# A change to a kernel

A Trainium2 kernel in Tile for eight cores. Each change is traced through the code before it is run; then its result is given, and at the end why.

## The inputs

From the reference program:

~~~python
D_MODEL = 1024
BATCH = 1
SEQ = 512
DEPTH = 2
N_MIXERS = 2
N_META = 16
N_HEADS = 8
HEAD_DIM = D_MODEL // (2 * N_HEADS)
V_DIM = 2 * HEAD_DIM
CONV_WIDTH = 3
CONV_GROUPS = 8
D_FF = 4 * D_MODEL
Q_BLOCK = 128
RMS_EPS = 1e-6
N_ATTN_LAYERS = (DEPTH + 1) // 2
N_CONV_LAYERS = DEPTH // 2
DEPTH_2 = 1
CHUNK = 64
D_MIX = D_MODEL
D_POOL = D_MIX // 2
POOL_WINDOWS = (2, 4, 8, 16)
N_POOL_GROUPS = len(POOL_WINDOWS)
POOL_GROUP = D_POOL // N_POOL_GROUPS
D_RWKV = D_MIX - D_POOL
RWKV_HEAD = 64
N_RWKV_HEADS = D_RWKV // RWKV_HEAD
DECAY_LORA = 64
AAA_LORA = 64
D_SHIFT = 3 * D_RWKV + DECAY_LORA + AAA_LORA
D_IN = 2 * D_POOL + D_SHIFT + D_RWKV
NORM_EPS = 1e-6
GN_EPS = 64e-5
_drawn_inputs = setup_float32
def setup_float32(seed=0):
    out = dict(first_inputs(seed))
    for name, value in second_inputs(seed + 1).items():
        if name != "x":
            out[name + "_2"] = value
    return out
def setup_float32(seed=0):
    import zlib
    import numpy as np
    out = dict(_drawn_inputs(seed))
    spreads = {}
    factors = {'pool_scale_2': 7.931,
     'a0_2': 6.386,
     'k_k_2': 21.71,
     'k_a_2': 3.415,
     'gn_gain_2': 6.109,
     'gn_bias_2': 28.195}
    for name, (base, spread) in spreads.items():
        noise = np.random.default_rng([zlib.crc32(name.encode()), seed]).standard_normal(out[name].shape)
        drawn = base * np.exp(spread * noise) if base else spread * noise
        out[name] = __import__('jax').numpy.asarray(drawn.astype(out[name].dtype))
    for name, factor in factors.items():
        out[name] = (out[name] * factor).astype(out[name].dtype)
    return out
def setup_inputs():
    return {k: jnp.asarray(v).astype(jnp.bfloat16) for k, v in setup_float32(0).items()}
~~~

## The kernel

This version passes the check below. Parts that the changes do not touch are left out, as marked.

~~~python
import math
import concourse.bass as bass
from concourse import mybir
from concourse.masks import make_identity
BF = mybir.dt.bfloat16
F32 = mybir.dt.float32
U8 = mybir.dt.uint8
AF = mybir.ActivationFunctionType
OP = mybir.AluOpType
AXL = mybir.AxisListType
GROUPS = [list(range(8))]
EPS = 1e-6
GN_EPS = 64e-5
CDEC = math.exp(-0.5)
_ALL = ("core_a", "core_b", "hbm")
def input_shard_spec():
    return {
        "w_up": (None, None, _ALL),
        "w_down": (None, _ALL, None),
    }
def kernel(tc, ins, outs):
    nc = tc.nc
    V, S, G, T, SY = nc.vector, nc.scalar, nc.gpsimd, nc.tensor, nc.sync
    pid = nc.partition_id()
    def after(bi, dep):
        tc.add_manual_dep(bi.ins, dep.ins.name, mybir.DependencyInfo(mybir.DependencyClass.Sync, mybir.DependencyReason.DATA), reason="load gate")
    def bc(ap, shape, axis):
        return ap.unsqueeze(axis).to_broadcast(shape)
    S.preload_act_table_set("natural_log_exp_and_others")
    def nosync(bi, dep):
        tc.add_manual_dep(bi.ins, dep.ins.name, mybir.DependencyInfo(mybir.DependencyClass.NoSync, mybir.DependencyReason.DATA), reason="order")
    def rsq(out, in_, eps, scale=1.0, tmp=None, bias2=None):
        tmp = out if tmp is None else tmp
        n = out.shape[0]
        a = S.activation(out=tmp, in_=in_, func=AF.Ln, bias=eps[0:n], scale=scale)
        if bias2 is None:
            b = S.activation(out=out, in_=tmp, func=AF.Exp, scale=-0.5)
        else:
            b = S.activation(out=out, in_=tmp, func=AF.Exp, scale=-0.5, bias=bias2[0:n])
        return a, b
    with tc.sbuf_pool(name="wts", bufs=1) as W, tc.sbuf_pool(name="per", bufs=1) as P, tc.sbuf_pool(name="rot", bufs=2) as R2:
        win_cm = tc.sbuf_pool(name="win", bufs=1)
        WI = win_cm.__enter__()
        w_in1 = WI.tile([128, 8, 3072], BF, name="w_in1")
        warm = P.tile([128, 128], BF, name="warm")
        V.memset(warm[:], 0.0)
        xt = P.tile([128, 4, 1024], BF, name="xt", tag="ev")
        xts = [xt[:, t, :] for t in range(4)]
        for t in range(4):
            SY.dma_start(out=xts[t], in_=ins["x"][0, t * 128:(t + 1) * 128, :])
        xm = P.tile([16, 1024], BF, name="xm")
        S.dma_start(out=xm[:], in_=ins["meta_tokens"][:, :])
        wq = P.tile([128, 8, 3, 128], BF, name="wq", tag="dcv")
        for j in range(3):
            SY.dma_start(out=wq[:, :, j, :], in_=ins["w_in"][0, :, bass.ds(pid * 128 + j * 1024, 128)].rearrange("(k p) c -> p k c", p=128))
        vrow = P.tile([128, 128], BF, name="vrow")
        G.memset(vrow[:], 0.0)
        vrow2 = P.tile([128, 128], BF, name="vrow2")
        G.memset(vrow2[:], 0.0)
        S.dma_start(out=vrow[0:64, :], in_=ins["norm_g"].rearrange("l j (k p) -> (l j k) p", p=128))
        S.dma_start(out=vrow[104:105, :], in_=ins["subln_g"][:, :])
        lv = P.tile([128, 256], BF, name="lv")
        S.dma_start(out=lv[:], in_=ins["lambda_params"][0].rearrange("a b -> (a b)").partition_broadcast(128))
        def late_vectors(mm):
            after(SY.dma_start(out=vrow2[80:104, :], in_=ins["conv_w"][0].rearrange("j (k p) -> (j k) p", p=128)), mm)
            after(SY.dma_start(out=vrow2[64:72, :], in_=ins["norm_gain_2"][0].rearrange("(k p) -> k p", p=128)), mm)
            after(SY.dma_start(out=vrow2[72:80, :], in_=ins["final_gain_2"].rearrange("(k p) -> k p", p=128)), mm)
            mu = ins["shift_mu_2"][0]
            after(SY.dma_start(out=vrow2[105:106, :].rearrange("o (a b) -> o a b", a=2), in_=mu[0:1024].rearrange("(a b) -> a b", a=2)[:, bass.ds(pid * 64, 64)].unsqueeze(0)), mm)
            after(SY.dma_start(out=vrow2[106:107, 0:64], in_=mu[bass.ds(pid * 64 + 1024, 64)].unsqueeze(0)), mm)
            after(SY.dma_start(out=vrow2[107:108, :], in_=mu[1536:1664].unsqueeze(0)), mm)
            for i, nm in enumerate(["w0_2", "a0_2", "k_k_2", "k_a_2", "r_k_2", "gn_gain_2", "gn_bias_2"]):
                if nm == "r_k_2":
                    src = ins[nm][0].rearrange("h n -> (h n)")[bass.ds(pid * 64, 64)]
                else:
                    src = ins[nm][0, bass.ds(pid * 64, 64)]
                after(SY.dma_start(out=vrow2[108 + i:109 + i, :].rearrange("o (a b) -> o a b", a=2), in_=src.unsqueeze(0).to_broadcast([2, 64]).unsqueeze(0)), mm)
            after(SY.dma_start(out=vrow2[115:116, 0:64], in_=ins["pool_scale_2"][0, bass.ds(pid * 64, 64)].unsqueeze(0)), mm)
        epsc = P.tile([128, 4], F32, name="epsc")
        G.memset(epsc[:, 0:1], EPS)
        G.memset(epsc[:, 1:2], GN_EPS)
        G.memset(epsc[:, 2:3], 10 * math.log(2.0))
        G.memset(epsc[:, 3:4], 0.0)
        eps1, epsg, ln10, zero1 = epsc[:, 0:1], epsc[:, 1:2], epsc[:, 2:3], epsc[:, 3:4]
        ident = P.tile([128, 128], BF, name="ident")
        make_identity(nc, ident[:])
        onesD = P.tile([128, 128], BF, name="onesD")
        G.memset(onesD[:], 1.0 / 1024)
        ones128 = P.tile([128, 128], BF, name="ones128")
        G.memset(ones128[:], 1.0 / 128)
        slt = P.tile([128, 8], F32, name="slt")
        for h in range(8):
            G.memset(slt[:, h:h + 1], 8.0 * 2.0 ** -(h + 1))
        slope = P.tile([128, 1], F32, name="slope")
        V.tensor_copy(slope[:], slt[:, bass.ds(pid, 1)])
        bt_i = P.tile([128, 528], F32, name="bt_i", tag="part0")
        G.iota(bt_i[:], pattern=[[1, 528]], base=-400, channel_multiplier=-1, allow_small_or_imprecise_dtypes=True)
        bt = P.tile([128, 528], F32, name="bt", tag="part1")
        hold = []
        bti = V.tensor_scalar(out=bt[:], in0=bt_i[:], scalar1=slope[:], scalar2=None, op0=OP.mult)
        B8 = P.tile([128, 528], F32, name="B8", tag="part2")
        G.affine_select(out=B8[:], in_=bt[:], compare_op=OP.is_ge, fill=-1e30, base=400, pattern=[[-1, 528]], channel_multiplier=1)
        B8m = P.tile([2, 16], F32, name="B8m")
        bmi = P.tile([2, 16], F32, name="bmi")
        G.iota(bmi[:], pattern=[[1, 16]], base=-14, channel_multiplier=-1, allow_small_or_imprecise_dtypes=True)
        bmt = P.tile([2, 16], F32, name="bmt")
        bmti = V.tensor_scalar(out=bmt[:], in0=bmi[:], scalar1=slope[0:2], scalar2=None, op0=OP.mult)
        lastm = G.affine_select(out=B8m[:], in_=bmt[:], compare_op=OP.is_ge, fill=-1e30, base=14, pattern=[[-1, 16]], channel_multiplier=1)
        def load_sq(src, name, **kw):
            w = W.tile([128, 8, 1024], BF, name=name, tag="wo", bufs=2)
            return w
        hres = P.tile([128, 8, 66], F32, name="hres")
        halo = nc.dram_tensor("halo_rows", [8, 2, 1024], BF)
        nosync(G.dma_start(out=halo[0], in_=ins["meta_tokens"][14:16, :]), lastm)
        nosync(G.dma_start(out=halo[1:8], in_=ins["x"][0, 0:448, :].rearrange("(j t) d -> j t d", t=64)[:, 62:64, :]), lastm)
        xo = P.tile([66, 1024], BF, name="xo", tag="maT")
        nosync(G.dma_start(out=xo[2:66, :], in_=ins["x"][0, bass.ds(pid * 64, 64), :]), lastm)
        G.dma_start(out=xo[0:2, :], in_=halo[bass.ds(pid, 1)].rearrange("o t d -> (o t) d"))
        w_out0 = W.tile([128, 8, 1024], BF, name="w_out0", tag="wo", bufs=2)
        SY.dma_start(out=w_out0[:], in_=ins["w_out"][0].rearrange("(k p) c -> p k c", p=128))
        wup0 = W.tile([128, 8, 512], BF, name="wup0", tag="wup")
        SY.dma_start(out=wup0[:], in_=ins["w_up"][0].rearrange("(k p) c -> p k c", p=128))
        wdn0 = W.tile([128, 4, 1024], BF, name="wdn0", tag="wdn")
        SY.dma_start(out=wdn0[:], in_=ins["w_down"][0].rearrange("(k p) c -> p k c", p=128))
        for q in range(3):
            SY.dma_start(out=w_in1[:, q, :], in_=ins["w_in"][1, q * 128:(q + 1) * 128, :])
        hT = P.tile([128, 8, 528], BF, name="hT", tag="rec")
        QK = P.tile([128, 2, 528], BF, name="QK", tag="part3")
        Vt = [P.tile([128, 128], BF, name=f"Vt{t}") for t in range(4)]
        Vm = P.tile([16, 128], BF, name="Vm")
        ob = P.tile([128, 8, 66], BF, name="ob")
        oall = P.tile([128, 8, 66], BF, name="oall")
        vec = P.tile([128, 128], F32, name="vec")
        gs = P.tile([128, 1], F32, name="gs")
        psA_cm = tc.psum_pool(name="psA", bufs=1)
        PS = psA_cm.__enter__()
        def pst(shape=(128, 512), dt=F32, tag="A", bufs=3, name=None):
            return PS.tile(list(shape), dt, name=name or "pst", tag=tag, bufs=bufs)
        pwm = pst()
        def ballast(n, dep=None):
            for _ in range(n):
                mm = T.matmul(pwm[:, 0:128], warm[:], warm[:], start=True, stop=True)
                if dep is not None:
                    nosync(mm, dep)
        ballast(50)
        pv = pst(dt=BF, shape=(128, 128))
        pvt = T.transpose(pv[:], vrow[:], ident[:])
        vcopy = V.tensor_copy(vec[:], pv[:])
        gsi = V.tensor_scalar(out=gs[:], in0=vec[:, 104:105], scalar1=0.8, scalar2=None, op0=OP.mult)
        ballast(32, pvt)
        ss = P.tile([128, 5], F32, name="ss")
        V.memset(ss[:], 1024.0)
        rs = P.tile([128, 5], F32, name="rs")
        dgs = {}
        for lo, hi, work in ((0, 2, ((0, 0), (1, 1))), (2, 5, ((2, 1), (4, 0), (3, 0)))):
            for t, on_v in work:
                x, n = (xm, 16) if t == 4 else (xts[t], 128)
                if on_v:
                    junkv = R2.tile([128, 1024], BF, name="junkv")
                    V.tensor_tensor_reduce(out=junkv[0:n], in0=x[0:n, :], in1=x[0:n, :], scale=1.0, scalar=0.0, op0=OP.mult, op1=OP.add, accum_out=ss[0:n, t:t + 1])
                else:
                    junk = R2.tile([128, 1024], BF, name="junk")
                    sq_ = S.activation(out=junk[0:n], in_=x[0:n, :], func=AF.Square, accum_out=ss[0:n, t:t + 1])
            if lo == 2:
                nosync(sq_, rs_exp)
            rs_exp = rsq(rs[:, lo:hi], ss[:, lo:hi], eps1, scale=1.0 / 1024)[1]
            for t in range(lo, hi):
                dg = P.tile([128, 128], BF, name=f"dg{t}")
                lastdg = V.tensor_scalar(out=dg[:], in0=ident[:], scalar1=rs[:, t:t + 1], scalar2=None, op0=OP.mult)
                dgs[t] = dg
                if t >= 2:
                    hold.append(lastdg)
        lvv = lv[:].rearrange("p (a b n) -> p a b n", a=2, b=2)
        lpr = P.tile([128, 2, 64], F32, name="lpr")
        hold += [bti, bmti, gsi]
        l0 = V.tensor_tensor(out=lpr[:], in0=lvv[:, :, 0, :], in1=lvv[:, :, 1, :], op=OP.mult)
        nosync(l0, lastdg)
        lsum = P.tile([128, 2], F32, name="lsum")
        V.tensor_reduce(out=lsum[:], in_=lpr[:], axis=AXL.X, op=OP.add)
        lex = P.tile([128, 2], F32, name="lex")
        S.activation(out=lex[:], in_=lsum[:], func=AF.Exp)
        nlam = P.tile([128, 1], F32, name="nlam")
        V.tensor_scalar(out=nlam[:], in0=lex[:, 1:2], scalar1=lex[:, 0:1], scalar2=-0.2, op0=OP.subtract, op1=OP.add)
        def stageA(x, n, col0, t):
            dg = dgs[t]
            for q in range(2):
                pt = pst()
                for kk in range(4):
                    k = 4 * q + kk
                    T.matmul(pt[:, kk * n:(kk + 1) * n], x[0:n, k * 128:(k + 1) * 128], dg[0:n, 0:n], start=True, stop=True)
                if q == 0:
                    evac = V.tensor_tensor(out=hT[:, 4 * q:4 * q + 4, col0:col0 + n], in0=pt[:, 0:4 * n].rearrange("p (k n) -> p k n", k=4),
                                    in1=bc(vec[:, 4 * q:4 * q + 4], [128, 4, n], 2), op=OP.mult)
                    if t == 0:
                        for bi in hold:
                            nosync(bi, evac)
                else:
                    for kk in range(4):
                        S.activation(out=hT[:, 4 + kk, col0:col0 + n], in_=pt[:, kk * n:(kk + 1) * n], func=AF.Copy, scale=vec[:, 4 + kk:5 + kk])
            if t == 0:
                ballast(10)
            pq = pst()
            for j in range(2):
                for k in range(8):
                    T.matmul(pq[:, j * n:(j + 1) * n], wq[:, k, j, :], hT[:, k, col0:col0 + n], start=(k == 0), stop=(k == 7))
# ... lines 206 to 209 left out
        def attend(i):
# ... lines 211 to 214 left out
            sums = R2.tile([128, 2], F32, name="sums")
            nmx = R2.tile([128, 2], F32, name="nmx")
            ps, ds = [], []
            for c in range(2):
                sp = pst(tag="S", bufs=2, name="sp")
                qc, kc = QK[64 * c:64 * c + 64, 0, q0:q0 + nq], QK[64 * c:64 * c + 64, 1]
                tn = R2.tile([128, 528], F32, name="tn")
                acc = nmx[0:nq, c:c + 1]
                if i == 3:
                    spm = pst(name="spm")
                    nmm = R2.tile([128, 1], F32, name="nmm")
# ... lines 226 to 236 left out
                p = R2.tile([128, 528], BF, name=f"p{c}")
                S.activation(out=p[0:nq, 0:16 + nk], in_=tn[0:nq, 0:16 + nk], func=AF.Exp, bias=nmx[0:nq, c:c + 1], scale=-1.0, accum_out=sums[0:nq, c:c + 1])
                ps.append(p)
                rr = R2.tile([128, 1], F32, name=f"rr{c}")
                V.reciprocal(rr[0:nq], sums[0:nq, c:c + 1])
                dd = R2.tile([128, 128], BF, name=f"d{c}")
# ... lines 243 to 251 left out
            am = R2.tile([16, 128], BF, name="am")
            V.tensor_copy(am[:, 0:nq], po[0:16, 256:256 + nq])
            nb = nk // 128
            if nb:
                aT = R2.tile([128, 512], BF, name="aT")
# ... lines 257 to 266 left out
            sq = R2.tile([128, 128], BF, name="sqo")
            S.activation(out=sq[:, 0:nq], in_=po[:, 0:nq], func=AF.Square)
            T.matmul(po[:, 128:128 + nq], ones128[:], sq[:, 0:nq], start=True, stop=True)
            rsd = R2.tile([128, 128], F32, name="rsd")
# ... lines 271 to 280 left out
        def tile_qkv(t):
            pq = stageA(xts[t], 128, 16 + 128 * t, t)
            V.tensor_copy(Vt[t][:], pq[:, 256:384])
# ... lines 284 to 290 left out
        for q in range(2):
# ... lines 292 to 297 left out
            V.tensor_copy(hres[:, 4 * q:4 * q + 4, :], pr[:, 0:264].rearrange("p (k n) -> p k n", k=4))
        def exchange(dst, src, **kw):
            with tc.collective(replica_groups=GROUPS, shared_outs=[dst], sems=1) as cc:
                (recv,) = cc.sems
                inc = cc.remote_dma_broadcast_einops(dst, src, remote_sem=recv, **kw)
                cc.wait_inc(recv, inc, acquire=[dst])
        exchange(oall[:], ob[:], rearrange="R p S f -> S p R f")
        psA_cm.__exit__(None, None, None)
        PS_cm = tc.psum_pool(name="psB", bufs=1)
        PS = PS_cm.__enter__()
        def ps1(name="b", dt=F32, w=512):
            return PS.tile([128, w], dt, name=name, tag="B", bufs=8)
        M_ = P
        def stat_rstd(sq, n):
            st = ps1("st")
            for k in range(8):
                T.matmul(st[:, 0:n], onesD[:], sq[:, k, 0:n], start=(k == 0), stop=(k == 7))
            rstd = R2.tile([128, 66], F32, name="rstd")
            rsq(rstd[:, 0:n], st[:, 0:n], eps1)
            return rstd
        def post_norm(mps, gcol, n, o):
            sq = R2.tile([128, 8, 66], BF, name="sq")
            mg = R2.tile([128, 8, 66], F32, name="mg")
            for q in range(2):
                S.activation(out=sq[:, 4 * q:4 * q + 4, 0:n], in_=mps[q], func=AF.Square)
                V.tensor_tensor(out=mg[:, 4 * q:4 * q + 4, 0:n], in0=mps[q], in1=bc(vec[:, gcol + 4 * q:gcol + 4 * q + 4], [128, 4, n], 2), op=OP.mult)
            rstd = stat_rstd(sq, n)
            V.tensor_tensor(out=mg[:, :, 0:n], in0=mg[:, :, 0:n], in1=bc(rstd[:, 0:n], [128, 8, n], 1), op=OP.mult)
            V.tensor_tensor(out=hres[:, :, o:o + n], in0=hres[:, :, o:o + n], in1=mg[:, :, 0:n], op=OP.add)
        def pre_norm(gcol, n, o, out):
            sq = R2.tile([128, 8, 66], BF, name="sq")
            hg = R2.tile([128, 8, 66], F32, name="hg")
            S.activation(out=sq[:, :, 0:n], in_=hres[:, :, o:o + n], func=AF.Square)
            V.tensor_tensor(out=hg[:, :, 0:n], in0=hres[:, :, o:o + n], in1=bc(vec[:, gcol:gcol + 8], [128, 8, n], 2), op=OP.mult)
            rstd = stat_rstd(sq, n)
            V.tensor_tensor(out=out, in0=hg[:, :, 0:n], in1=bc(rstd[:, 0:n], [128, 8, n], 1), op=OP.mult)
        def proj(w, rhs, n, hook=None):
            mps = []
            for q in range(2):
                pm = ps1("pm")
                for kk in range(4):
                    c = 4 * q + kk
                    for k in range(8):
                        mm = T.matmul(pm[:, kk * n:(kk + 1) * n], w[:, k, c * 128:(c + 1) * 128], rhs(k), start=(k == 0), stop=(k == 7))
                        if hook is not None and c == 0 and k == 0:
                            hook(mm)
                mps.append(pm[:, 0:4 * n].rearrange("p (k n) -> p k n", k=4))
            return mps
        def mlp(wup, wdn, gpre, gpost, n, o, l, hooks, hook2):
            hb = R2.tile([128, 8, n], BF, name=f"hb{l}", bufs=1)
            pre_norm(gpre, n, o, hb[:])
            ev = P.tile([128, 8, 8, n], BF, name=f"ev{l}", tag="ev")
            exchange(ev[:], hb[:], repeat="R p a f -> S p R a f")
            aT = P.tile([128, 4, 2, 4 * n], BF, name=f"aT{l}", tag="maT")
            for j in range(4):
                for hf in range(2):
                    pu = ps1("pu")
                    for k in range(8):
                        mm = T.matmul(pu[:, 0:4 * n], wup[:, k, j * 128:(j + 1) * 128], ev[:, 4 * hf:4 * hf + 4, k, :], start=(k == 0), stop=(k == 7))
                    if j == 0 and hf == 0:
                        hooks(mm)
                    ru = R2.tile([128, 4 * n], BF, name="ru")
                    S.activation(out=ru[:], in_=pu[:, 0:4 * n], func=AF.Relu)
                    V.tensor_tensor(out=aT[:, j, hf, :], in0=ru[:], in1=ru[:], op=OP.mult)
            rec = P.tile([128, 4, 8, 2, n], BF, name=f"rec{l}", tag="rec")
            parts = [P.tile([128, 8, 2, n], BF, name=f"part{l}{g}", tag=f"part{g}") for g in range(4)]
            with tc.collective(replica_groups=GROUPS, shared_outs=[rec[:]], sems=4) as cc:
                for g in range(4):
                    for c in range(2):
                        for hf in range(2):
# ... lines 368 to 375 left out
                            else:
                                S.copy(out=dst, in_=src)
                    inc = cc.remote_dma_broadcast_einops(rec[:, g], parts[g][:], remote_sem=cc.sems[g], rearrange="R p S c f -> S p R c f")
                    cc.wait_inc(cc.sems[g], inc, acquire=[rec[:, g]])
            mps = []
            for q in range(2):
# ... lines 382 to 390 left out
        w_out1 = W.tile([128, 8, 1024], BF, name="w_out1", tag="wo", bufs=2)
        def load_win(lo, hi, mm):
            for q in range(lo, hi):
                after(SY.dma_start(out=w_in1[:, q, :], in_=ins["w_in"][1, q * 128:(q + 1) * 128, :]), mm)
        wz = W.tile([128, 8, 576], BF, name="wz")
        lw = P.tile([128, 64], BF, name="lw")
        pw = P.tile([128, 64], BF, name="pw")
        later = {}
        def load_wz(lo, hi, mm):
            wi = ins["w_in_2"][0].rearrange("(k p) c -> p k c", p=128)
            for (c0, wd, off) in ((256, 128, 2560), (0, 64, pid * 64 + 1024), (64, 64, pid * 64 + 1536),
                                  (128, 64, pid * 64 + 2048), (192, 64, pid * 64 + 2688),
                                  (384, 128, (pid // 2) * 128), (512, 64, pid * 64 + 512))[lo:hi]:
                src = wi[:, :, off:off + wd] if isinstance(off, int) else wi[:, :, bass.ds(off, wd)]
                after(SY.dma_start(out=wz[:, :, c0:c0 + wd], in_=src), mm)
        def hook_a(mm):
            later["mm"] = mm
            load_win(6, 8, mm)
            late_vectors(mm)
        def hook_b(mm):
            after(SY.dma_start(out=w_out1[:], in_=ins["w_out"][1].rearrange("(k p) c -> p k c", p=128)), mm)
            later["wup"] = W.tile([128, 8, 512], BF, name="wup1", tag="wup")
            later["wdn"] = W.tile([128, 4, 1024], BF, name="wdn1", tag="wdn")
            after(SY.dma_start(out=later["wup"][:], in_=ins["w_up"][1].rearrange("(k p) c -> p k c", p=128)), mm)
            after(SY.dma_start(out=later["wdn"][:], in_=ins["w_down"][1].rearrange("(k p) c -> p k c", p=128)), mm)
# ... lines 416 to 422 left out
        def gate(bi):
            after(bi, later["mm"])
        def cmask(name, dt=BF):
            t = P.tile([128, 128], dt, name=name)
            return t
        bones = P.tile([128, 128], BF, name="bones")
# ... lines 429 to 431 left out
        b64 = P.tile([128, 128], BF, name="b64")
        gate(G.tensor_scalar(out=b64[:], in0=bones[:], scalar1=1.0 / 64, scalar2=None, op0=OP.mult))
        cent = P.tile([128, 128], BF, name="cent")
        G.tensor_tensor(out=cent[:], in0=ident[:], in1=b64[:], op=OP.subtract)
        rkm = P.tile([128, 128], BF, name="rkm")
        gate(G.tensor_scalar(out=rkm[:], in0=bones[:], scalar1=vec[:, 112:113], scalar2=None, op0=OP.mult))
        I32 = mybir.dt.int32
        pi = R2.tile([128, 64], I32, name="pi")
        gate(G.iota(pi[:], pattern=[[0, 64]], base=0, channel_multiplier=1))
        V.tensor_scalar(out=pi[:], in0=pi[:], scalar1=63, scalar2=None, op0=OP.bitwise_and)
        fi = R2.tile([128, 64], I32, name="fi")
        gate(G.iota(fi[:], pattern=[[1, 64]], base=0, channel_multiplier=0))
        xi = R2.tile([128, 64], I32, name="xi")
        V.tensor_tensor(out=xi[:], in0=pi[:], in1=fi[:], op=OP.bitwise_xor)
        mk = P.tile([128, 5, 64], BF, name="mk")
        for j, op in enumerate((OP.is_gt, OP.is_lt, OP.is_le, OP.is_lt, OP.is_le)):
            V.tensor_tensor(out=mk[:, j, :], in0=pi[:], in1=fi[:], op=op)
        i64 = P.tile([128, 64], BF, name="i64")
        V.tensor_tensor(out=i64[:], in0=pi[:], in1=fi[:], op=OP.is_equal)
        lmask = []
        for lb in range(6):
            ybm = R2.tile([128, 64], I32, name="ybm")
            V.tensor_scalar(out=ybm[:], in0=xi[:], scalar1=lb, scalar2=None, op0=OP.logical_shift_right)
            lm = P.tile([128, 4, 2, 64], U8, name=f"lm{lb}")
# ... lines 456 to 459 left out
        smask = P.tile([128, 256], F32, name="smask")
        gate(G.memset(smask[:], 1.0))
        gate(G.memset(smask[:].rearrange("p (c t) -> p c t", t=64)[:, :, 0:1], 0.0))
        ptab = P.tile([128, 8, 5], F32, name="ptab")
# ... lines 464 to 468 left out
        pcol = P.tile([128, 5], F32, name="pcol")
        V.tensor_copy(pcol[:], ptab[:, bass.ds(pid, 1), :].rearrange("p o c -> p (o c)"))
        cnt = P.tile([128, 16], F32, name="cnt")
        gate(G.iota(cnt[:], pattern=[[1, 16]], base=1, channel_multiplier=0, allow_small_or_imprecise_dtypes=True))
        rcnt = P.tile([128, 17], F32, name="rcnt")
# ... lines 474 to 476 left out
        v2 = P.tile([128, 8], F32, name="v2")
# ... lines 478 to 481 left out
        hc = P.tile([128, 8, 66], BF, name="hc")
        pre_norm(32, 66, 0, hc[:])
        wup1, wdn1 = later["wup"], later["wdn"]
        w2 = W.tile([128, 8, 1024], BF, name="w2", tag="wo", bufs=2)
        def load_w2(hh, mm):
            after(SY.dma_start(out=w2[64 * hh:64 * hh + 64], in_=ins["w_out_2"][0, 512 * hh:512 * hh + 512, :].rearrange("(r p) c -> p r c", p=64)), mm)
        def hook_d(mm):
            load_wz(0, 7, mm)
            after(SY.dma_start(out=lw[0:64, :], in_=ins["w_up_2"][0, :, bass.ds(pid * 64, 64)]), mm)
            after(SY.dma_start(out=lw[64:128, :], in_=ins["a_up_2"][0, :, bass.ds(pid * 64, 64)]), mm)
            after(SY.dma_start(out=pw[:], in_=ins["pool_w_2"][0, bass.ds(pid // 2, 1), :, bass.ds((pid % 2) * 64, 64)].rearrange("o c d -> (o c) d")), mm)
        dcv = P.tile([128, 24, 128], BF, name="dcv")
        for jk in range(24):
            G.tensor_scalar(out=dcv[:, jk, :], in0=ident[:], scalar1=vec[:, 80 + jk:81 + jk], scalar2=None, op0=OP.mult)
        by = P.tile([128, 8, 64], BF, name="by")
        for q in range(2):
# ... lines 498 to 505 left out
            cs = R2.tile([128, 4, 66], BF, name="cs")
            S.copy(out=cs[:], in_=pcs[0])
            cu = R2.tile([128, 4, 66], BF, name="cu")
            V.tensor_tensor(out=cu[:], in0=pcs[1], in1=cs[:], op=OP.mult)
            bs = R2.tile([128, 4, 64], BF, name="bs")
# ... lines 511 to 521 left out
        X = P.tile([128, 4, 2, 64], BF, name="X")
        G.tensor_copy(X[:].rearrange("p a b t -> p (a b) t"), i64[:].unsqueeze(1).to_broadcast([128, 8, 64]))
        late_cm = tc.sbuf_pool(name="late", bufs=1, reuse_waits="tile")
        LT = late_cm.__enter__()
        h5 = LT.tile([128, 8, 64], BF, name="h5")
        pre_norm(64, 64, 2, h5[:])
        ev = P.tile([128, 8, 8, 64], BF, name="ev2", tag="ev")
        exchange(ev[:], h5[:], repeat="R p a f -> S p R a f")
        def zmm(c0, m):
            pz = ps1("pz")
            for k in range(8):
                later["zmm"] = T.matmul(pz[0:m, :], wz[:, k, c0:c0 + m], ev[:, :, k, :], start=(k == 0), stop=(k == 7))
            return pz
        def shifted(pz, idx):
            zs = R2.tile([128, 513], BF, name="zs")
            G.memset(zs[:, 0:1], 0.0)
            S.activation(out=zs[:, 1:513], in_=pz[:], func=AF.Copy, scale=vec[:, 105 + idx:106 + idx])
            return zs
        def chunked(ap, hh):
            return ap.rearrange("p (s two t) -> p s two t", two=2, t=64)[:, :, hh, :]
        def shift_split(pz, zs, idx, dsts):
            for (dst, row) in dsts:
                for hh in range(2):
                    V.scalar_tensor_tensor(out=dst[64 * hh:64 * hh + 64].rearrange("p (s t) -> p s t", t=64), in0=chunked(pz[row:row + 64, :], hh), scalar=v2[row:row + 64, idx:idx + 1],
                                           in1=chunked(zs[row:row + 64, 0:512], hh), op0=OP.mult, op1=OP.add)
        def lt(shape, dt, name):
            return LT.tile(shape, dt, name=name)
# ... lines 549 to 556 left out
        tanhs.append(S.activation(out=sh3[0:64, :], in_=sh3[0:64, :], func=AF.Tanh))
# ... lines 558 to 565 left out
        tanhs.append(S.activation(out=thw[:], in_=plw[:, 0:256], func=AF.Tanh, scale=0.5, bias=v2[:, 3:4]))
        tha = lt([128, 256], F32, "tha")
        tanhs.append(S.activation(out=tha[:], in_=pla[:, 0:256], func=AF.Tanh, scale=0.5, bias=v2[:, 4:5]))
        zs = shifted(pz1, 0)
        shift_split(pz1, zs, 0, ((ks_, 64), (rs_, 0)))
        logw = lt([128, 256], F32, "logw")
        V.tensor_scalar(out=logw[:], in0=thw[:], scalar1=-CDEC / 2, scalar2=-CDEC / 2, op0=OP.mult, op1=OP.add)
        L = lt([128, 256], F32, "Lc")
        V.tensor_tensor_scan(out=L[:], data0=smask[:], data1=logw[:], initial=0.0, op0=OP.mult, op1=OP.add)
        L3 = L[:].rearrange("p (c t) -> p c t", t=64)
        D1 = lt([128, 256], F32, "D1")
        D13 = D1[:].rearrange("p (c t) -> p c t", t=64)
        V.tensor_tensor(out=D13, in0=L3, in1=L3[:, :, 31:32].to_broadcast([128, 4, 64]), op=OP.subtract)
        D3 = lt([128, 256], F32, "D3")
        V.tensor_tensor(out=D3[:], in0=D1[:], in1=logw[:], op=OP.subtract)
        E1, E2, E3 = [lt([128, 256], F32, n) for n in ("E1", "E2", "E3")]
        S.activation(out=E3[:], in_=D3[:], func=AF.Exp)
        S.activation(out=E2[:], in_=D1[:], func=AF.Exp, scale=-1.0)
        S.activation(out=E1[:], in_=D1[:], func=AF.Exp)
        kk0 = lt([128, 256], F32, "kk0")
        G.tensor_scalar(out=kk0[:], in0=ks_[:], scalar1=vec[:, 110:111], scalar2=None, op0=OP.mult)
        ksq = lt([128, 256], BF, "ksq")
        S.activation(out=ksq[:], in_=ks_[:], func=AF.Square, scale=vec[:, 110:111])
        pks = ps1("pks")
        T.matmul(pks[:, 0:256], bones[:], ksq[:], start=True, stop=True)
        rn = lt([128, 256], F32, "rn")
        V.tensor_scalar(out=rn[:], in0=pks[:, 0:256], scalar1=1e-24, scalar2=None, op0=OP.max)
        kt = lt([128, 256], F32, "kt")
        V.tensor_scalar(out=kt[:], in0=tha[:], scalar1=v2[:, 5:6], scalar2=v2[:, 6:7], op0=OP.mult, op1=OP.add)
        k2 = lt([128, 256], F32, "k2")
        V.tensor_tensor(out=k2[:], in0=kt[:], in1=ks_[:], op=OP.mult)
        kap = lt([128, 256], BF, "kap")
        V.tensor_tensor(out=kap[:], in0=k2[:], in1=E2[:], op=OP.mult)
        na = lt([128, 256], F32, "na")
        G.tensor_scalar(out=na[:], in0=tha[:], scalar1=-0.5, scalar2=-0.5, op0=OP.mult, op1=OP.add)
        nae = lt([128, 256], F32, "nae")
        G.tensor_tensor(out=nae[:], in0=na[:], in1=E2[:], op=OP.mult)
        AR = lt([128, 2, 256], BF, "AR")
        V.tensor_tensor(out=AR[:, 1, :], in0=rs_[:], in1=E1[:], op=OP.mult)
        pz2 = zmm(128, 128)
        zs = shifted(pz2, 1)
        shift_split(pz2, zs, 1, ((vs_, 0), (gb_, 64)))
        tgb = lt([128, 256], F32, "tgb")
        tanhs.append(S.activation(out=tgb[:], in_=gb_[:], func=AF.Tanh, scale=0.5))
        pz5 = zmm(512, 64)
        tga = P.tile([64, 512], F32, name="tga", tag="maT")
        tanhs.append(S.activation(out=tga[:], in_=pz5[0:64, :], func=AF.Tanh, scale=0.5))
        pre = S.preload_act_table_set("natural_log_exp_and_others")
        for tt in tanhs:
            nosync(pre, tt)
        la, _ = rsq(rn[:], rn[:], zero1, scale=2.0 ** 20, bias2=ln10)
        nosync(la, pre)
        kk = lt([128, 256], F32, "kk")
        V.tensor_tensor(out=kk[:], in0=kk0[:], in1=rn[:], op=OP.mult)
        V.tensor_tensor(out=AR[:, 0, :], in0=kk[:], in1=E3[:], op=OP.mult)
        bn = lt([128, 256], BF, "bn")
        V.tensor_tensor(out=bn[:], in0=kk[:], in1=nae[:], op=OP.mult)
        pz4 = zmm(384, 128)
        u0 = P.tile([128, 528], F32, name="u0", tag="part0")
        G.memset(u0[:, 0:16], 0.0)
        S.copy(out=u0[:, 16:528], in_=pz4[:])
        def ch(c):
            return slice(64 * (c % 2), 64 * (c % 2) + 64), c // 2, slice(64 * (c // 2), 64 * (c // 2) + 64)
        CM = lt([128, 4, 5, 64], BF, "CM")
        TOK = lt([128, 4, 5, 64], BF, "TOK")
        WU = lt([128, 4, 2, 64], BF, "WU")
        ptk = ps1("ptk", dt=BF, w=1024)
        ptv = ptk[:].rearrange("p (s j t) -> p s j t", s=4, j=4)
        for c in range(8):
            rows, sl, cols = ch(c)
            T.transpose(ptv[rows, sl, 2, :], kap[rows, cols], ident[rows, rows])
            T.transpose(ptv[rows, sl, 3, :], vs_[rows, cols], ident[rows, rows])
        S.copy(out=TOK[:, :, 3:5, :], in_=ptv[:, :, 2:4, :])
        pas = []
        for sl in range(4):
            pa = ps1("pa")
            pas.append(pa)
            for hh in range(2):
                rows, _, cols = ch(2 * sl + hh)
                arv = AR[rows, :, cols]
                T.matmul(pa[rows, 0:64], AR[rows, 0, cols], bn[rows, cols], start=True, stop=True)
                T.matmul(pa[rows, 64:192].rearrange("p (a t) -> p a t", a=2), bn[rows, cols], arv, start=True, stop=True)
                T.matmul(pa[rows, 192:320].rearrange("p (a t) -> p a t", a=2), kap[rows, cols], arv, start=True, stop=True)
            V.tensor_tensor(out=CM[:, sl], in0=pa[:, 0:320].rearrange("p (a t) -> p a t", a=5), in1=mk[:], op=OP.mult)
        for g in range(2):
            V.copy_predicated(X[:, 2 * g:2 * g + 2], lmask[0][:, 2 * g:2 * g + 2], CM[:, 2 * g:2 * g + 2, 0:2, :])
        ptk2 = ps1("ptk2", dt=BF, w=1024)
        ptv2 = ptk2[:, 0:512].rearrange("p (s j t) -> p s j t", s=4, j=2)
        def side_work():
            for c in range(8):
                rows, sl, cols = ch(c)
                T.transpose(ptv2[rows, sl, 0, :], AR[rows, 0, cols], ident[rows, rows])
                T.transpose(ptv2[rows, sl, 1, :], bn[rows, cols], ident[rows, rows])
            S.copy(out=TOK[:, :, 0, :], in_=ptv2[:, :, 0, :])
            S.copy(out=TOK[:, :, 2, :], in_=ptv2[:, :, 1, :])
            pm = ps1("pmv")
            for c in range(8):
                rows, sl, cols = ch(c)
                T.matmul(pm[rows, cols], CM[rows, sl, 3, :], TOK[rows, sl, 4, :], start=True, stop=True)
            S.copy(out=TOK[:, :, 1, :], in_=pm[:, 0:256].rearrange("p (s t) -> p s t", t=64))
        for li in range(1, 6):
            last = li == 5
            lo = 1 if last else 0
            m12s, rrs, mss = [], [], []
            for g in range(2):
                m12 = ps1("m12")
                m12v = m12[:, 0:256].rearrange("p (s d t) -> p s d t", s=2, d=2)
                for c in range(4 * g, 4 * g + 4):
                    rows, sl, _ = ch(c)
                    if not last:
                        T.matmul(m12v[rows, sl - 2 * g, 0, :], CM[rows, sl, 1, :], X[rows, sl, 0, :], start=True, stop=True)
                    T.matmul(m12v[rows, sl - 2 * g, 1, :], CM[rows, sl, 0, :], X[rows, sl, 1, :], start=True, stop=True)
                ms = R2.tile([128, 2, 2, 64], BF, name=f"ms{g}")
                S.copy(out=ms[:, :, lo:2, :], in_=m12v[:, :, lo:2, :])
                mss.append(ms)
            if li == 1:
                side_work()
            for g in range(2):
                rr = ps1("rr")
                rrv = rr[:, 0:256].rearrange("p (s d t) -> p s d t", s=2, d=2)
                for c in range(4 * g, 4 * g + 4):
                    rows, sl, _ = ch(c)
                    if not last:
                        T.matmul(rrv[rows, sl - 2 * g, 0, :], X[rows, sl, 1, :], mss[g][rows, sl - 2 * g, 0, :], start=True, stop=True)
                    T.matmul(rrv[rows, sl - 2 * g, 1, :], X[rows, sl, 0, :], mss[g][rows, sl - 2 * g, 1, :], start=True, stop=True)
                V.copy_predicated(X[:, 2 * g:2 * g + 2, lo:2, :], lmask[li][:, 2 * g:2 * g + 2, lo:2, :], rrv[:, :, lo:2, :])
        lcx = lt([128, 4], F32, "lcx")
        G.memset(lcx[0:64, 0:1], 0.0)
        G.tensor_copy(lcx[64:128, :], D13[0:64, :, 63])
        G.tensor_copy(lcx[0:64, 1:4], D13[64:128, 0:3, 63])
        G.tensor_tensor(out=lcx[:], in0=lcx[:], in1=L3[:, :, 31], op=OP.add)
        esc = lt([128, 4], F32, "esc")
        S.activation(out=esc[:], in_=lcx[:], func=AF.Exp)
        RQ = lt([128, 4, 64], BF, "RQ")
        GT = lt([128, 4, 64], BF, "GT")
        HS = lt([128, 4, 64], F32, "HS")
        Z = lt([128, 4, 64], BF, "Z")
        G.memset(Z[0:64, 0, :], 0.0)
        pwu = ps1("pwu")
        pwv = pwu[:].rearrange("p (s t) -> p s t", s=4)
        for g in range(2):
            for c in range(4 * g, 4 * g + 4):
                rows, sl, _ = ch(c)
                T.matmul(pwv[rows, sl, :], X[rows, sl, 1, :], TOK[rows, sl, 0:2, :].rearrange("p a t -> p (a t)"), start=True, stop=True)
            (S.copy if g == 0 else V.tensor_copy)(out=WU[:, 2 * g:2 * g + 2].rearrange("p s a t -> p s (a t)"), in_=pwv[:, 2 * g:2 * g + 2, :])
        pg = ps1("pg")
        ph = ps1("ph")
        prq = ps1("prq")
        yps = ps1("yps")
        for c in range(8):
            rows, sl, cols = ch(c)
            if c < 7:
                orow, _, ocol = ch(c + 1)
                T.matmul(ph[orow, ocol], TOK[rows, sl, 3, :], TOK[rows, sl, 4, :], start=True, stop=False)
                T.matmul(ph[orow, ocol], TOK[rows, sl, 2, :], WU[rows, sl, 1, :], start=False, stop=True)
            T.matmul(pg[rows, cols], WU[rows, sl, 0, :], TOK[rows, sl, 2, :], start=True, stop=True)
        phv = ph[:, 0:256].rearrange("p (s t) -> p s t", t=64)
        V.tensor_tensor(out=HS[64:128], in0=phv[64:128], in1=esc[64:128].unsqueeze(2).to_broadcast([64, 4, 64]), op=OP.mult)
        V.tensor_copy(Z[64:128, 0, :], HS[64:128, 0, :])
        V.tensor_tensor(out=GT[:], in0=pg[:, 0:256].rearrange("p (s t) -> p s t", t=64), in1=i64[:].unsqueeze(1).to_broadcast([128, 4, 64]), op=OP.add)
        V.tensor_tensor(out=HS[0:64, 1:4], in0=phv[0:64, 1:4], in1=esc[0:64, 1:4].unsqueeze(2).to_broadcast([64, 3, 64]), op=OP.mult)
        pzcs = []
        yzp = ps1("yzp")
        def outputs():
            for c in range(8):
                rows, sl, cols = ch(c)
                T.matmul(prq[rows, cols], WU[rows, sl, 0, :], CM[rows, sl, 2, :], start=True, stop=True)
            for c in range(8):
                rows, sl, cols = ch(c)
                T.matmul(yps[rows, cols], TOK[rows, sl, 4, :], CM[rows, sl, 4, :], start=True, stop=False)
                T.matmul(yps[rows, cols], WU[rows, sl, 1, :], CM[rows, sl, 2, :], start=False, stop=True)
            V.tensor_tensor(out=RQ[:].rearrange("p s t -> p (s t)"), in0=prq[:, 0:256], in1=AR[:, 1, :], op=OP.add)
        for c in range(1, 7):
            rows, sl, cols = ch(c)
            orow, osl, _ = ch(c + 1)
            pz_ = ps1("pzc")
            T.matmul(pz_[orow, 0:64], GT[rows, sl, :], Z[rows, sl, :], start=True, stop=True)
            V.scalar_tensor_tensor(out=Z[orow, osl, :], in0=pz_[orow, 0:64], scalar=esc[orow, osl:osl + 1], in1=HS[orow, osl, :], op0=OP.mult, op1=OP.add)
            if c == 1:
                outputs()
        for c in range(8):
            rows, sl, cols = ch(c)
            T.matmul(yzp[rows, cols], Z[rows, sl, :], RQ[rows, sl, :], start=True, stop=True)
        prev = u0
        for l in range(4):
            nx = P.tile([128, 528], F32, name=f"us{l}", tag=f"part{1 + l % 2}")
            G.memset(nx[:, 0:16], 0.0)
            G.tensor_scalar(out=nx[:, 16:528], in0=prev[:, 16 - (1 << l):528 - (1 << l)], scalar1=pcol[:, l:l + 1], scalar2=None, op0=OP.mult)
            G.tensor_tensor(out=nx[:, 16:528], in0=nx[:, 16:528], in1=prev[:, 16:528], op=OP.add)
            prev = nx
        pl = P.tile([128, 512], F32, name="pl", tag="part3")
        G.tensor_scalar(out=pl[:, 16:512], in0=prev[:, 32:528], scalar1=rcnt[:, 16:17], scalar2=None, op0=OP.mult)
        G.tensor_tensor(out=pl[:, 0:16], in0=prev[:, 16:32], in1=rcnt[:, 0:16], op=OP.mult)
        plb = lt([128, 512], BF, "plb")
        G.tensor_tensor(out=plb[:], in0=pl[:], in1=u0[:, 16:528], op=OP.subtract)
        V.tensor_scalar(out=tga[:], in0=tga[:], scalar1=0.5, scalar2=0.5, op0=OP.mult, op1=OP.add)
        V.tensor_tensor(out=tga[:], in0=tga[:], in1=pz5[0:64, :], op=OP.mult)
        pmix = ps1("pmix")
        T.matmul(pmix[0:64, :], pw[:], plb[:], start=True, stop=True)
        ysrc = lt([128, 8, 64], BF, "ysrc")
        V.scalar_tensor_tensor(out=ysrc[0:64].rearrange("p a b -> p (a b)"), in0=pmix[0:64, :], scalar=vec[0:64, 115:116], in1=tga[:], op0=OP.mult, op1=OP.mult)
        rk = lt([128, 256], BF, "rk")
        G.tensor_tensor(out=rk[:], in0=rs_[:], in1=k2[:], op=OP.mult)
        pbo = ps1("pbo")
        T.matmul(pbo[:, 0:256], rkm[:], rk[:], start=True, stop=True)
        V.tensor_scalar(out=tgb[:], in0=tgb[:], scalar1=0.5, scalar2=0.5, op0=OP.mult, op1=OP.add)
        sg = lt([128, 256], F32, "sg")
        V.tensor_tensor(out=sg[:], in0=tgb[:], in1=gb_[:], op=OP.mult)
        p1 = lt([128, 256], F32, "p1")
        V.tensor_tensor(out=p1[:], in0=pbo[:, 0:256], in1=vs_[:], op=OP.mult)
        V.scalar_tensor_tensor(out=p1[:], in0=p1[:], scalar=vec[:, 114:115], in1=sg[:], op0=OP.add, op1=OP.mult)
        sgg = lt([128, 256], F32, "sgg")
        V.tensor_scalar(out=sgg[:], in0=sg[:], scalar1=vec[:, 113:114], scalar2=None, op0=OP.mult)
        yi = lt([128, 256], F32, "yi")
        S.copy(out=yi[:], in_=yps[:, 0:256])
        yb = lt([128, 256], BF, "yb")
        V.tensor_tensor(out=yb[:], in0=yzp[:, 0:256], in1=yi[:], op=OP.add)
        pyc = ps1("pyc")
        T.matmul(pyc[:, 0:256], cent[:], yb[:], start=True, stop=True)
        ysq = lt([128, 256], BF, "ysq")
        S.activation(out=ysq[:], in_=pyc[:, 0:256], func=AF.Square)
        yg = lt([128, 256], F32, "yg")
        V.tensor_tensor(out=yg[:], in0=pyc[:, 0:256], in1=sgg[:], op=OP.mult)
        pva = ps1("pva")
        T.matmul(pva[:, 0:256], b64[:], ysq[:], start=True, stop=True)
        rv = lt([128, 256], F32, "rv")
        rsq(rv[:], pva[:, 0:256], epsg)
        V.tensor_tensor(out=yg[:], in0=yg[:], in1=rv[:], op=OP.mult)
        for hh in range(2):
            V.tensor_tensor(out=ysrc[64:128].rearrange("p (s two) t -> p s two t", two=2)[:, :, hh, :], in0=yg[64 * hh:64 * hh + 64].rearrange("p (s t) -> p s t", t=64),
                            in1=p1[64 * hh:64 * hh + 64].rearrange("p (s t) -> p s t", t=64), op=OP.add)
        yall = LT.tile([128, 8, 64], BF, name="yall")
        exchange(yall[:], ysrc[:], rearrange="R p S f -> S p R f")
        mps = proj(w2, lambda k: yall[:, k, :], 64)
        for q in range(2):
            V.tensor_tensor(out=hres[:, 4 * q:4 * q + 4, 2:66], in0=mps[q], in1=hres[:, 4 * q:4 * q + 4, 2:66], op=OP.add)
        xf = LT.tile([128, 8, 64], BF, name="xf")
        pre_norm(72, 64, 2, xf[:])
        pf = ps1("pf", dt=BF, w=1024)
        for n in range(8):
            T.transpose(pf[64 * (n // 4):64 * (n // 4) + 64, 128 * (n % 4):128 * (n % 4) + 128], xf[:, n, :], ident[:])
        fo = LT.tile([128, 512], BF, name="fo")
        V.tensor_copy(fo[:, 0:256], pf[:, 0:256])
        S.copy(out=fo[:, 256:512], in_=pf[:, 256:512])
        allo = P.tile([128, 8, 512], BF, name="allo", tag="ev")
        exchange(allo[:], fo[:], repeat="R p f -> S p R f")
        for hh in range(2):
            eng = SY if hh == 0 else S
            eng.dma_start(out=outs[0][0].rearrange("(r t) d -> t r d", t=64)[:, :, 512 * hh:512 * hh + 512], in_=allo[64 * hh:64 * hh + 64])
        late_cm.__exit__(None, None, None)
        PS_cm.__exit__(None, None, None)
~~~

## The check

Each version is built for the chip and then run in the instruction-level simulator with its race detector on. The run must end, and the outputs must be finite and agree with the reference within bounds. A version can fail by a data race, a semaphore race, a deadlock, NaN or inf, wrong values, a read of memory that it has not written, or a refusal by the build. The simulator fills memory that was never written with NaN and refuses most reads of bytes that still belong to an earlier tile. Tile gives a tile its slot at its first write; tiles of one tag take their slots in the order in which the code first writes them, while other ready work may be reordered; a deadlock over slots is found when the kernel is built. The race detector takes semaphore waits and drains, with what follows from them, as order. Queue order serves between TensorE's matmuls and transposes, except in the row-tile case below; on another engine it does not order a compute instruction's write after an earlier compute instruction's read, whatever the distance. It also counts as data races, when nothing orders them, two engines on one PSUM bank and 32-partition quadrant, reads included; two matmuls from different row tiles of one tiling mode into one bank and quadrant; and two Pool instructions in which different Q7 cores both read or both write the same 16 partitions, the cores being counted from each operand's start partition. A wait on an engine's compute instruction covers its earlier compute instructions. Most reads of SBUF or PSUM bytes last written under another tensor's name are refused, padding included.

## Change 1, to the kernel above

~~~diff
--- before.py
+++ after.py
@@ -2,6 +2,7 @@
 import concourse.bass as bass
 from concourse import mybir
 from concourse.masks import make_identity
+from concourse.replica_groups import get_cc_xor_peer_info
 BF = mybir.dt.bfloat16
 F32 = mybir.dt.float32
 U8 = mybir.dt.uint8
@@ -764,6 +765,8 @@
         T.matmul(pmix[0:64, :], pw[:], plb[:], start=True, stop=True)
         ysrc = lt([128, 8, 64], BF, "ysrc")
         V.scalar_tensor_tensor(out=ysrc[0:64].rearrange("p a b -> p (a b)"), in0=pmix[0:64, :], scalar=vec[0:64, 115:116], in1=tga[:], op0=OP.mult, op1=OP.mult)
+        allo = P.tile([128, 8, 512], BF, name="allo", tag="ev")
+        G.memset(allo[:], 0.0)
         rk = lt([128, 256], BF, "rk")
         G.tensor_tensor(out=rk[:], in0=rs_[:], in1=k2[:], op=OP.mult)
         pbo = ps1("pbo")
@@ -807,8 +810,14 @@
         fo = LT.tile([128, 512], BF, name="fo")
         V.tensor_copy(fo[:, 0:256], pf[:, 0:256])
         S.copy(out=fo[:, 256:512], in_=pf[:, 256:512])
-        allo = P.tile([128, 8, 512], BF, name="allo", tag="ev")
-        exchange(allo[:], fo[:], repeat="R p f -> S p R f")
+        with tc.collective(replica_groups=GROUPS, shared_outs=[allo[:]], sems=1) as cc:
+            for arm in tc.SwitchCoreId([mybir.EngineType.Pool]):
+                r = arm.logical % 8
+                peers = [get_cc_xor_peer_info(arm.logical - r + j, j, node_id_4=arm.node_id_4) for j in range(8)]
+                cc.remote_dma(allo[:, r, :], fo[:], remote_sem=cc.sems[0], pid=peers[r].peer_pid, routing_id=peers[r].peer_routing_id,
+                              dma_engine_mask=peers[r].peer_dma_mask)
+                if r == 0:
+                    cc.wait_inc(cc.sems[0], sum(p.peer_dma_mask.bit_count() for p in peers), acquire=[allo[:]])
         for hh in range(2):
             eng = SY if hh == 0 else S
             eng.dma_start(out=outs[0][0].rearrange("(r t) d -> t r d", t=64)[:, :, 512 * hh:512 * hh + 512], in_=allo[64 * hh:64 * hh + 64])
~~~

### Trace

1. Hunks in order.
 - The import hunk adds `get_cc_xor_peer_info`.
 - The middle hunk moves `allo` (tag "ev", pool `P`, bufs=1, [128, 8, 512] BF) ahead of `rk`, and adds `G.memset(allo[:], 0.0)` on Pool.
 - The last hunk replaces `exchange(allo[:], fo[:], ...)` by a collective with one semaphore. In it, a per-core switch on Pool issues one `cc.remote_dma` per core, and `cc.wait_inc` stands only under `if r == 0`.

2. Does the earlier `allo` fit its slot? It needs 8 × 512 × 2 = 8192 bytes per partition. `ev2` is [128, 8, 8, 64] BF, also 8192 bytes, so tag "ev" does not grow.

3. Does the early first write land on live `ev2` data, or wait for ever? The readers of `ev2` are the `zmm` matmuls. The last printed one is `pz4 = zmm(384, 128)`; `pz5`, `pz2` and `pz1` come earlier. All precede the memset in the code. The memset waits for TensorE to finish `pz4`, and `pz4` depends on nothing that Pool issues after the memset. The write order in the tag stays `ev2`, then `allo`, so there is no cycle.

4. Is the memset legal? `allo` is in SBUF, and Pool may write SBUF. The next Pool instruction, `rk`, writes other bytes. Each core of the eight fills its own 16 partitions of `allo`, so within the memset no partition is shared between Q7 cores.

5. Who sends to whom? `peers[j]` is built from core `arm.logical - r + j`, the j-th of the group, with XOR distance `j`. Core j XOR j is 0.
 - r = 0: distance 0, target core 0 itself, slice `allo[:, 0, :]`.
 - r = 3: distance 3, 3 XOR 3 = 0, slice `allo[:, 3, :]` on core 0.
 - r = 7: 7 XOR 7 = 0, slice `allo[:, 7, :]` on core 0.
 So the pattern is a gather onto core 0, where the old exchange placed all eight slices on every core.

6. Does core 0 wait for enough? Eight transfers arrive, each on the engines of its sender's mask. The wait is the sum of `peer_dma_mask.bit_count()` over all eight. The Trainium skill's DMA page says that each participating engine's last descriptor writes +1 after that engine's data. A wait on the sum over all senders is then the full count, which no subset can reach. Whether this call posts exactly one increment per mask bit is builder behaviour not printed, so no fault is drawn from it.

7. Can a remote write reach core 0's `allo` before its memset? `shared_outs=[allo[:]]` declares the destination, as the old `exchange` did for `dst`. The memset is a local access to that tile and comes before the collective. The printed lines show no bypass of that declaration; the builder's handshake itself is not printed. The eight writes go to eight separate 1024-byte slices and do not overlap.

8. Is `fo` complete when sent? Columns 0:256 come from VectorE and 256:512 from ScalarE. Both are ordinary tile writes before `cc.remote_dma` reads `fo[:]`, so the tile dependency covers both halves. On each core `fo` has no later writer.

9. What do cores 1 to 7 hold in `allo`? No `peers[r]` targets them, and even their own `fo` goes to core 0. The only write to their `allo` is the memset. The missing wait in those arms is therefore neither a hang nor a race, since nothing arrives there. The memset also prevents an unwritten or stale read.

10. What do these cores output? The two final DMAs lie outside the switch: `outs[0][0].rearrange(...)`, with `allo[64 * hh:64 * hh + 64]` as source, for hh 0 and 1, on SY and S. Every core runs them over all 512 × 1024 elements. Core 0 writes the assembled result; cores 1 to 7 write 0.0 everywhere. Before the change every core wrote the full result. The values are finite, and they are far from the normalised output with its final gain.

11. Does anything confine the output to core 0? `input_shard_spec` shards only `w_up` and `w_down`; nothing printed declares an output that only core 0 owns. If only core 0's copy were compared, the version would agree. The printed lines do not establish that.

12. Weighing: slot order, memset, source data and the count on core 0 show no earlier fault. The certain effect is that seven of eight cores write a zero output. The forecast is finite wrong values, with the remaining doubt resting on which cores' outputs are compared.

Verdict before the run: it gives wrong values (chance of passing: 35 in 100).

### Result

The version passed the check.

## Why change 1 passed

A near version read memory that it had not written, or went out of bounds:

~~~text
concourse.bass_interp.WorkerFailure: Worker process crashed during simulation: 3 (exit code 1), 6 (exit code 1)
Worker 3 raised RuntimeError: Attempt to read data for sbuf tensor allo_2695 (id: 303) accessed memory that's potentially conflicting with
- ev2_2017 (line 529, id: 230)
(The other workers' errors are in this exception's `raised`, and on stderr.)
~~~

From that version to this one:

~~~diff
--- before.py
+++ after.py
@@ -766,4 +766,6 @@
         ysrc = lt([128, 8, 64], BF, "ysrc")
         V.scalar_tensor_tensor(out=ysrc[0:64].rearrange("p a b -> p (a b)"), in0=pmix[0:64, :], scalar=vec[0:64, 115:116], in1=tga[:], op0=OP.mult, op1=OP.mult)
+        allo = P.tile([128, 8, 512], BF, name="allo", tag="ev")
+        G.memset(allo[:], 0.0)
         rk = lt([128, 256], BF, "rk")
         G.tensor_tensor(out=rk[:], in0=rs_[:], in1=k2[:], op=OP.mult)
@@ -809,5 +811,4 @@
         V.tensor_copy(fo[:, 0:256], pf[:, 0:256])
         S.copy(out=fo[:, 256:512], in_=pf[:, 256:512])
-        allo = P.tile([128, 8, 512], BF, name="allo", tag="ev")
         with tc.collective(replica_groups=GROUPS, shared_outs=[allo[:]], sems=1) as cc:
             for arm in tc.SwitchCoreId([mybir.EngineType.Pool]):
~~~

The easiest place to break is the `allo` of the seven cores that receive nothing. `peers[r]` likely points every sender at the group's first core, so on the others `G.memset(allo[:], 0.0)` is the only write before both final DMAs read all of `allo`.

The near version had no such line. Its worker 3 reported that a read of `allo_2695` met bytes of `ev2_2017`, the earlier tile of tag "ev"; worker 6 also crashed, with its error not printed. The deciding rule comes from the message and the check: most reads of bytes that still belong to an earlier tile are refused, this one included. The memset puts the whole 8192 bytes per partition under `allo`'s name, after `pz4 = zmm(384, 128)` has read `ev2`.

On the first core, `cc.wait_inc(..., acquire=[allo[:]])` announces the sum of all eight masks' bits, so the later DMAs wait for every slice. They stand after the join, which pads the other arms to the same count; those cores do not hang.

The other cores then store zeros, finite but not the result. Since the version passed, their output copies evidently do not decide the comparison; no printed line states that rule, and it is inferred from the pass. The chip: not run.

The trace in hindsight. Step 12 went wrong in its conclusion, "The forecast is finite wrong values". Its sentence before that, that seven of eight cores write a zero output, follows from the code; that the zero stores fail the check was assumed. Step 11 had put the right question, "only core 0's copy were compared", and left it open; step 12 then ranked the open point as a fault. Nothing printed says whose copy counts. `input_shard_spec` describes inputs only, and the check says "the outputs". What the code did show was a consistent gather: `peers[r]`, a count only under `if r == 0`, and a memset giving the other cores something legal to read.

Step 9 reached the right conclusion for an incomplete reason. The final DMAs stand after the switch, so they wait for the largest count over the arms; the join's padding, not merely the lack of arrivals, keeps the other cores from hanging. Its remark that the memset prevents a stale read was correct and was the real point. Steps 2 and 3 hold on recount.

To carry over. When an all-to-all exchange becomes a gather to one core, check that every core that still reads the destination has written it under that tile's name, and establish whose output is compared before calling the other cores' contents wrong values.
